# A change to a kernel

A Trainium2 kernel in raw Bass. Each change is traced through the code before it is run; then its result is given, and at the end why.

## The inputs

From the reference program:

~~~python
D_MODEL = 2048
BATCH = 1
SEQ = 256
DEPTH = 1
NUM_MIXERS = 2
EPS = 1e-6
ATT_HEAD_DIM = 64
ATT_Q_HEADS = D_MODEL // ATT_HEAD_DIM
ATT_KV_HEADS = ATT_Q_HEADS // 8
ATT_GROUP = ATT_Q_HEADS // ATT_KV_HEADS
WINDOW = 128
ATT_BLOCK = WINDOW
ROPE_THETA = 10000.0
QKV_WIDTH = (ATT_Q_HEADS + 2 * ATT_KV_HEADS) * ATT_HEAD_DIM
SSM_D_INNER = 2 * D_MODEL
SSM_HEAD_DIM = 64
SSM_HEADS = SSM_D_INNER // SSM_HEAD_DIM
SSM_GROUPS = 8
SSM_HEADS_PER_GROUP = SSM_HEADS // SSM_GROUPS
SSM_STATE = 128
SSM_CONV = 4
SSM_CHUNK = 256
SSM_CONV_DIM = SSM_D_INNER + 2 * SSM_GROUPS * SSM_STATE
SSM_IN_WIDTH = SSM_D_INNER + SSM_CONV_DIM + SSM_HEADS
SSM_NORM_GROUP = SSM_D_INNER // SSM_GROUPS
D_FF = -(-(8 * D_MODEL) // (3 * 256)) * 256
N_ATTN_LAYERS = (DEPTH + NUM_MIXERS - 1) // NUM_MIXERS
N_SSM_LAYERS = DEPTH // NUM_MIXERS
DEPTH_2 = 2
CHUNK = 64
N_A_LAYERS = DEPTH_2 // 2
N_B_LAYERS = DEPTH_2 - N_A_LAYERS
A_INNER = 2 * D_MODEL
A_HEADS = 8
A_DV = A_INNER // A_HEADS
def setup_inputs(seed=0):
    out = dict(first_inputs(seed))
    for name, value in second_inputs(seed + 1).items():
        if name != "x":
            out[name + "_2"] = value
    return out
def setup_inputs(seed=0):
    import zlib
    import numpy as np
    out = dict(_drawn_inputs(seed))
    spreads = {}
    factors = {'mixer_norm': 8.0,
     'ffn_norm': 5.032,
     'attn_q_norm': 8.0,
     'attn_k_norm': 8.0,
     'attn_sinks': 21.608,
     'g_post_2': 23.848,
     'a_conv_b_2': 64.0,
     'a_g_head_2': 31.608,
     'kv_ada_b_2': 17.595,
     'kv_g_2': 37.927,
     'ada_b_2': 6.431,
     'g_pre_2': 5.75,
     'a_conv_w_2': 3.17,
     'b_rel_2': 4.819}
    for name, (base, spread) in spreads.items():
        noise = np.random.default_rng([zlib.crc32(name.encode()), seed]).standard_normal(out[name].shape)
        drawn = base * np.exp(spread * noise) if base else spread * noise
        out[name] = jnp.asarray(drawn.astype(out[name].dtype))
    for name, factor in factors.items():
        out[name] = (out[name] * factor).astype(out[name].dtype)
    return out
~~~

## The kernel

This version passes the check below. Parts that the changes do not touch are left out, as marked.

~~~python
from collections import deque
from contextlib import ExitStack
import numpy as np
import concourse.bass as bass
from concourse import mybir
F32 = mybir.dt.float32
F32R = mybir.dt.float32r
BF16 = mybir.dt.bfloat16
I32 = mybir.dt.int32
ALU = mybir.AluOpType
ACT = mybir.ActivationFunctionType
AX = mybir.AxisListType
D = 2048
# ... lines 14 to 20 left out
CM, CF, CG0, CG1, CKG, CC = 0, 16, 32, 48, 64, 80
# ... lines 22 to 25 left out
CGH = 352
NCOL = 384
RQ, RK, RF, RS, RG = 0, 64, 128, 160, 192
NROW = 208
class Queue:
    def __init__(self, sem):
        self.sem = sem
# ... lines 33 to 35 left out
    def need(self, *marks):
        for m in marks:
            if m is None:
                continue
            if isinstance(m, (list, Marks)):
                self.need(*m)
                continue
            sem, value = m
            if self.seen.get(id(sem), 0) < value:
                self.seen[id(sem)] = value
                self.ops.append(lambda e, s=sem, v=value: e.wait_ge(s, v))
    def do(self, fn, mark=True):
        if not mark:
            self.ops.append(fn)
            return None
        self.count += 1
        self.ops.append(lambda e, s=self.sem: fn(e).then_inc(s, 1))
        return (self.sem, self.count)
    def last(self):
        return (self.sem, self.count) if self.count else None
# ... lines 56 to 58 left out
class Marks(list):
    pass
def build(nc, A, out):
    ctx = ExitStack()
    with ctx:
        def sb(name, shape, dt=F32):
            return ctx.enter_context(nc.sbuf_tensor(name, shape, dt))
        def sem(name):
            return ctx.enter_context(nc.semaphore(name))
# ... lines 68 to 70 left out
        XTH = sb("XTH", [128, 16, 256], F32R)
        XTL = sb("XTL", [128, 16, 256], F32R)
        YTH = sb("YTH", [128, 16, 256], F32R)
        YTL = sb("YTL", [128, 16, 256], F32R)
        X = sb("X", [128, 2, 2048])
        YA = sb("YA", [128, 2, 2048])
        GG = sb("GG", [128, 2048])
        AR = sb("AR", [128, 8576])
        ident = sb("ident", [128, 128])
# ... lines 80 to 84 left out
        cols = sb("cols", [128, NCOL])
        mods = sb("mods", [128, 6, 16])
        SC = sb("SC", [128, 16])
# ... lines 88 to 90 left out
        SQ = sb("SQ", [128, 512], BF16)
        ZG = sb("ZG", [128, 2, 512])
        PS = [ctx.enter_context(nc.psum_tensor(f"PS{i}", [128, 512], F32)) for i in range(8)]
        Gb = [[PS[0], PS[1]], [PS[2], PS[3]]]
# ... lines 95 to 101 stand in the diff
        s_wg = sem("s_wg")
        s_z = sem("s_z")
        s_out = sem("s_out")
        def ar(off, *shape):
            n = int(np.prod(shape))
            v = AR[:, off:off + n]
            if len(shape) == 1:
                return v
            names = "abcd"[:len(shape)]
            return v.rearrange(f"p ({' '.join(names)}) -> p {' '.join(names)}",
                               **{k: s for k, s in zip(names, shape)})
# ... lines 113 to 117 left out
        def bank():
            for k in range(4):
                i = (tnext[0] + k) % 4
                if not tbusy[i]:
                    tnext[0] = (i + 1) % 4
                    tbusy[i] = True
                    pe.need(tfree[i])
                    return i, Tb[i]
            raise AssertionError("no work bank")
        def give(i, *marks):
            tbusy[i] = False
            tfree[i] = Marks(marks)
        gfree = [[None, None], [None, None]]
        def setup():
# ... lines 132 to 135 left out
            def sel(ap, op, fill, base, pat, cm):
                return pool.do(lambda e: e.affine_select(out=ap, in_=ap, compare_op=op, fill=fill, base=base,
                                                         pattern=pat, channel_multiplier=cm))
# ... lines 139 to 141 left out
            sel(mcT[:], ALU.is_ge, NEG, 0, [[1, 128]], -1)
            for c in (0, 256):
                s = mband[0:64, c + 64:c + 128]
                pool.do(lambda e, s=s: e.memset(s, NEG))
# ... lines 146 to 158 stand in the diff
            for ch in (4, 0, 1, 2, 3):
                items += [("G", "qkv", A["qkv"][ch, kp]) for kp in range(8)]
        def split_order(src, ks, nk0):
# ... lines 162 to 182 left out
        for h in range(8):
            for c in range(4):
                src = A["aqk"][h] if c == 0 else A["avoz"][8 * (c - 1) + h]
                items += [("G", "ain", src[k]) for k in range(8)]
            if h % 4 == 3:
                o = split_order("aout", list(range(8)), 6)
                items += [("G", "aout", A["aout"][c, k + 8 * (h // 4)]) for c, k in o]
        n_second = len(items)
# ... lines 191 to 197 stand in the diff
        COLS = {VSH0: 0, VSC0: 1, VSHK: 2, VSCK: 3, VSH1: 4, VSC1: 5}
        def vec_items(v):
            name, c0 = {VSH0: ("ada0", 0), VSC0: ("ada0", 4), VGT0: ("ada0", 8), VSHK: ("kada", 0),
                        VSCK: ("kada", 4), VSH1: ("ada1", 0), VSC1: ("ada1", 4), VGT1: ("ada1", 8)}[v]
# ... lines 202 to 232 left out
        def emit_dma(i):
# ... lines 234 to 241 left out
            sp.do(lambda e, src=src: e.dma_start(dst, src).then_inc(s_w[s], 16), False)
# ... lines 243 to 297 left out
        modmark = {}
# ... lines 299 to 327 left out
        active = []
        def step():
            for gen in list(active):
                if next(gen, "end") == "end":
                    active.remove(gen)
# ... lines 333 to 338 stand in the diff
        m_sc = [None]
# ... lines 340 to 350 left out
        def unit(TH, TL, kts, par, first, last, ready):
# ... lines 352 to 356 left out
            if first:
                pe.need(gfree[par][0], gfree[par][1])
# ... lines 359 to 364 stand in the diff
                    s0 = first and j == 0
                    s1 = last and j == len(kts) - 1
# ... lines 367 to 370 left out
                    fin = j == len(kts) - 1 and t == 1
# ... lines 372 to 380 left out
        def chunk(TH, TL, ready, nk=8):
            par = cidx[0] % 2
            cidx[0] += 1
            for k in range(nk):
                m = unit(TH, TL, (2 * k, 2 * k + 1), par, k == 0, k == nk - 1, ready)
            chunkmark[par] = m
            return par, m
        def outproj(ready, nk, evac, tail=()):
            n0 = nk - 2
            pars = []
            for c in (0, 1):
                par = cidx[0] % 2
                cidx[0] += 1
# ... lines 394 to 400 stand in the diff
                evac(c, pars[c], m)
            for c in (2, 3):
                par, m = chunk(YTH, YTL, ready, nk)
                evac(c, par, m)
        ytready = [None] * 16
        xtready = [None] * 16
        def T_hl(i, p, kts, TH, TL, ready, scale=None, m=None):
            act.need(m)
            for j, kt in enumerate(kts):
                src, h = p[:, 256 * j:256 * j + 256], TH[:, kt]
                sc = 1.0 if scale is None else scale(kt)
                mh = act.do(lambda e, src=src, h=h, sc=sc: e.activation(h, src, ACT.Copy, scale=sc))
            dve.need(mh)
            for j, kt in enumerate(kts):
                src, h, l = p[:, 256 * j:256 * j + 256], TH[:, kt], TL[:, kt]
                if scale is None:
                    ml = dve.do(lambda e, src=src, h=h, l=l: e.tensor_tensor(l, src, h.bitcast(F32), ALU.subtract))
                else:
                    ml = dve.do(lambda e, src=src, h=h, l=l, sc=scale(kt): e.scalar_tensor_tensor(
# ... lines 420 to 426 stand in the diff
            pool.need(m, mconst)
            w = tmp.shape[1]
            return pool.do(lambda e: e.tensor_tensor(dst, tmp, nhalf[:, 0:w], ALU.pow))
        ssx = st[:, 0:8]
        ssy = st[:, 8:16]
        rst = st[:, 16:18]
        rtmp = st[:, 18:20]
        red = st[:, 20:22]
# ... lines 435 to 490 stand in the diff
                    else:
                        last = act.do(lambda e, src=src, o=o, s=scale(kt), bi=bias(kt): e.activation(
# ... lines 493 to 507 stand in the diff
            act.need(m, act.last())
            return act.do(lambda e: e.activation(o, xs, ACT.Square, accum_out=ssx[:, 4 * t + c:4 * t + c + 1]))
        ssmarks = []
        def evac_add(c, par, m, sq):
            dve.need(m)
            for t in range(2):
                xs, p = X[:, t, 512 * c:512 * c + 512], Gb[par][t][:, :]
                md = dve.do(lambda e, xs=xs, p=p: e.tensor_tensor(xs, xs, p, ALU.add))
# ... lines 516 to 525 stand in the diff
        TWO_PI = 2.0 * np.pi
# ... lines 527 to 537 left out
        def rotary():
# ... lines 539 to 542 left out
            for dst, quarter in ((ssn, 0.0), (csn, 0.25)):
                chain(lambda e, q=quarter: e.tensor_scalar(nn, ang, 1.0 / TWO_PI, q, ALU.mult, ALU.add))
                chain(lambda e: e.tensor_scalar(nn, nn, MAGIC, -MAGIC, ALU.add, ALU.add))
                src = ang
                for c in parts:
                    chain(lambda e, c=c, src=src: e.scalar_tensor_tensor(out=rr, in0=nn, scalar=-c, in1=src,
                                                                         op0=ALU.mult, op1=ALU.add))
                    src = rr
# ... lines 551 to 555 left out
            for Ct, St, g in ((CGq, SGq, RQ), (CGk, SGk, RK)):
                for t in range(2):
                    g1, g2 = rows[:, g:g + 32], rows[:, g + 32:g + 64]
                    for o, a, b, sgn in ((Ct[:, t, 0:32], csn, g1, 1.0), (Ct[:, t, 32:64], csn, g2, 1.0),
                                         (St[:, t, 0:32], ssn, g2, -1.0), (St[:, t, 32:64], ssn, g1, 1.0)):
# ... lines 561 to 571 stand in the diff
            q = COLS[v]
            return lambda kt: mods[:, q, kt:kt + 1]
        dve.need(mx_cols)
# ... lines 575 to 580 stand in the diff
        KD = ar(2560, 4, 2, 64)
        QS = ar(3072, 2, 512)
        RT = ar(4096, 512)
# ... lines 584 to 590 stand in the diff
            o = u * 96 + f * 8
            return SMT[:, o:o + n]
        kready = [None]
        def rope(bk, n, Ct, St, t, dst, marks):
# ... lines 595 to 605 left out
        def head_rstd(bk, n, u, m):
            s = SQ2[:, 0:64 * n]
            act.need(m, dve_sq2[0])
            ma = act.do(lambda e: e.activation(s, bk, ACT.Square))
            dve.need(ma)
            m0 = dve.do(lambda e: e.tensor_reduce(sm(u, 0, n), s.rearrange("p (h d) -> p h d", d=64), AX.X, ALU.add))
            dve_sq2[0] = m0
            dve.need(m0)
            m1 = dve.do(lambda e: e.tensor_scalar(sm(u, 1, n), sm(u, 0, n), 1.0 / 64, EPS, ALU.mult, ALU.add))
            pool.need(m1, mconst)
            return ma, pool.do(lambda e: e.tensor_tensor(sm(u, 2, n), sm(u, 1, n), nhalf[:, 0:n], ALU.pow))
        dve_sq2 = [None]
        def kv_work(par, m):
# ... lines 619 to 622 left out
            for t in range(2):
# ... lines 624 to 647 left out
                a1 = act.do(lambda e, bv=bv, t=t: e.activation(KE[0:64, :, 128 * t:128 * t + 128], bv[0:64], ACT.Copy))
                a2 = act.do(lambda e, bv=bv, t=t: e.activation(KO[64:128, :, 128 * t:128 * t + 128], bv[64:128],
                                                               ACT.Copy))
# ... lines 651 to 671 stand in the diff
                i, b = bank()
                pe.need(mq)
                for j in range(4):
                    mt = pe.do(lambda e, j=j, b=b, t=t: e.transpose(b[:, 128 * j:128 * j + 128],
                                                                    QS[:, t, 128 * j:128 * j + 128], ident[:]), j == 3)
                qsfree[t] = mt
                act.need(mt, qtfree[t])
# ... lines 679 to 693 stand in the diff
                for x, h in enumerate(hs):
# ... lines 695 to 701 left out
                mx, ng = sm(u, 5)[:, h0:h0 + nh], sm(u, 6)[:, h0:h0 + nh]
                dve.need(mt)
                m1 = dve.do(lambda e: e.tensor_reduce(mx, b[:, :].rearrange("p (a k) -> p a k", k=w), AX.X, ALU.max))
                dve.need(m1)
# ... lines 706 to 747 stand in the diff
                dve.need(m2)
                m3 = dve.do(lambda e: e.tensor_tensor(sm(u, 10), sm(u, 9), sm(u, 7), ALU.add))
                dve.need(m3)
                m4 = dve.do(lambda e: e.reciprocal(sm(u, 11), sm(u, 10)))
                dve.need(m4, mt, aofree[0])
                m5 = dve.do(lambda e: e.tensor_tensor(AO.rearrange("p (h d) -> p h d", d=64),
                                                      b[:, :].rearrange("p (h d) -> p h d", d=64),
# ... lines 755 to 761 stand in the diff
                    mt = pe.do(lambda e, j=j: e.transpose(b[:, 128 * j:128 * j + 128], AO[:, 128 * j:128 * j + 128],
                                                          ident[:]), j == 3)
                aofree[0] = mt
                act.need(mt)
                h, l = (Y[:, 4 * g:4 * g + 4, 128 * t:128 * t + 128] for Y in (YTH, YTL))
                bv = b[:, :].rearrange("p (a k) -> p a k", a=4)
                mh = act.do(lambda e: e.activation(h, bv, ACT.Copy))
# ... lines 769 to 809 stand in the diff
        MID = ar(5120, 2, 512)
        sgfree = [None, None]
        midfree = [None, None]
        def ffn_mid(slot, pg, mg, pu, mu):
            ms = []
# ... lines 815 to 822 left out
            for t in range(2):
                dve.need(ms[t], mu[0], midfree[t])
# ... lines 825 to 831 stand in the diff
                for j in range(2):
                    for t in range(2):
                        f = 128 * (2 * half + j)
# ... lines 835 to 837 left out
                kts = (4 * slot + 2 * half, 4 * slot + 2 * half + 1)
# ... lines 839 to 844 left out
        for gi, (f0, n) in enumerate(ffn_groups):
            ytfree[0] = gpe[-1]
            last = None
# ... lines 848 to 857 left out
        CV = ar(1024, 4, 256)
        SG = ar(2048, 1024)
# ... lines 860 to 863 left out
        QM = ar(5888, 4, 256)
# ... lines 865 to 874 left out
        WGH = YTH[:, 15].rearrange("p (a b) -> p a b", a=16)
        WGL = YTL[:, 15].rearrange("p (a b) -> p a b", a=16)
        Ut = ar(5120, 128)
        drain()
        while ada:
# ... lines 880 to 897 stand in the diff
        md = dve.do(lambda e: e.tensor_tensor(WGL, WGF, WGH.bitcast(F32), ALU.subtract))
# ... lines 899 to 971 left out
        def mix_head(h, ck):
            par, m = ck[0]
            act.need(m, free["QK"])
            a0 = act.do(lambda e: e.activation(QK[:, 0], Gb[par][0][:, :], ACT.Copy))
# ... lines 976 to 984 stand in the diff
                for j in range(2):
                    for t in range(2):
                        f = 128 * (2 * half + j)
# ... lines 988 to 1010 left out
            ms = act.do(lambda e: e.activation(SG, CV.rearrange("p a b -> p (a b)"), ACT.Sigmoid))
            dve.need(ms, free["QM"])
            mq = dve.do(lambda e: e.tensor_tensor(QM.rearrange("p a b -> p (a b)"), CV.rearrange("p a b -> p (a b)"),
# ... lines 1014 to 1023 left out
            act.need(mt, free["EE"], m_c[0])
# ... lines 1025 to 1032 stand in the diff
                pe.do(lambda e, f=f, b=b: e.matmul(b[:, 0:256], QM[:, 2 + f, 0:128], QM[:, f], start=(f == 0), stop=False), False)
# ... lines 1034 to 1046 left out
            v0 = act.do(lambda e: e.activation(VV[:, 0], Gb[par1][0][:, :], ACT.Copy))
# ... lines 1048 to 1055 stand in the diff
            pe.do(lambda e, b=b: e.matmul(b[:, 1:2], PM[:, 128:256], ones[:, 0:1], start=True, stop=False), False)
            mt = pe.do(lambda e, b=b: e.matmul(b[:, 1:2], PM[:, 256:384], ones[:, 0:1], start=False, stop=True))
            d1, rr1, sn, q1, q2, qr = (hd[:, h, 2 * q:2 * q + 2] for q in range(6))
# ... lines 1059 to 1103 left out
            for t in range(2):
                ms = act.do(lambda e, t=t: e.activation(G1[:, t], Gb[par2][t][:, :], ACT.Sigmoid))
# ... lines 1106 to 1109 left out
            par3, m3 = ck[3]
# ... lines 1111 to 1115 left out
            for t in range(2):
# ... lines 1117 to 1121 left out
                y3 = dve.do(lambda e, t=t, s=s: e.tensor_tensor(G1[:, t], G1[:, t], s, ALU.mult))
# ... lines 1123 to 1129 stand in the diff
                for j in range(2):
                    for t in range(2):
                        f = 128 * (2 * half + j)
# ... lines 1133 to 1136 left out
                base = CGH + 4 * h - 4 * (h % 4)
# ... lines 1138 to 1177 left out
        for h in range(8):
# ... lines 1179 to 1184 left out
            for c in range(1, 4):
                if c == 2 and h:
                    drain([heads[-2]])
# ... lines 1188 to 1192 left out
        drain()
# ... lines 1194 to 1196 left out
        for c, t, md in post():
# ... lines 1198 to 1212 left out
        def to_T(dst, par, m, dfree, done):
            act.need(m, qcfree[0])
            a0 = act.do(lambda e: e.activation(QC[:, 0], Gb[par][0][:, :], ACT.Copy))
# ... lines 1216 to 1223 stand in the diff
                for j in range(2):
                    for t in range(2):
                        f = 128 * (2 * half + j)
# ... lines 1227 to 1230 left out
                ma = act.do(lambda e, b=b, half=half: e.activation(
# ... lines 1232 to 1250 left out
        ready = ytready
        for j in range(4):
            par, m = chunk(YTH, YTL, ready)
            ready = None
            active.append(to_T(KT[:, 4 * j:4 * j + 4], par, m, ymfree, kdone))
# ... lines 1256 to 1262 stand in the diff
        s2free = [None, None]
        p2free = [None, None]
        def load_z(j):
            pool.need(zfree[0])
# ... lines 1267 to 1277 stand in the diff
            smf = lambda hh, f, n=2: sm2[:, 4 * j + hh, f:f + n]
            def score(hh):
                h = 4 * j + hh
                i, b = bank()
# ... lines 1282 to 1308 left out
            def turn(hh):
                i, b = bank()
                s = SSb[hh % 2]
                pe.need(S[hh][0])
                for x in range(3):
                    mt = pe.do(lambda e, x=x: e.transpose(b[:, 128 * x:128 * x + 128], s[:, 128 * x:128 * x + 128],
                                                          ident[:]), x == 2)
                s2free[hh % 2] = mt
                act.need(mt, p2free[hh % 2])
                ma = act.do(lambda e: e.activation(PT2[hh % 2], b[:, 0:384], ACT.Copy))
                give(i, ma)
                Tn[hh] = ma
            def pv(hh):
                h = 4 * j + hh
                i, b = bank()
                pt = PT2[hh % 2]
                pe.need(Tn[hh])
                v = [V2[:, k, 128 * h:128 * h + 128] for k in range(2)]
                pe.do(lambda e: e.matmul(b[:, 0:128], pt[:, 0:128], v[0], start=True, stop=True), False)
# ... lines 1328 to 1334 stand in the diff
                        out=z, in0=b[:, 128 * t:128 * t + 128], scalar=smf(hh, 4 + t, 1), in1=z, op0=ALU.mult,
# ... lines 1336 to 1359 stand in the diff
                for jj in range(2):
                    for t in range(2):
                        f = 128 * (2 * half + jj)
                        o = b[:, 256 * jj + 128 * t:256 * jj + 128 * t + 128]
                        mt = pe.do(lambda e, o=o, t=t, f=f: e.transpose(o, ZG[:, t, f:f + 128], ident[:]),
                                   jj == 1 and t == 1)
                kts = (4 * j + 2 * half, 4 * j + 2 * half + 1)
                act.need(ytfree[0])
# ... lines 1368 to 1387 stand in the diff
        od = out[0].rearrange("(t p) d -> p t d", p=128)
        for c, t, md in post():
            sp.need(md)
            sp.do(lambda e, c=c, t=t: e.dma_start(od[:, t, 512 * c:512 * c + 512],
                                                  X[:, t, 512 * c:512 * c + 512]).then_inc(s_out, 16), False)
# ... lines 1393 to 1395 left out
        def _(e):
            sp.play(e)
        @block.scalar
        def _(e):
            act.play(e)
        @block.vector
        def _(e):
# ... lines 1403 to 1415 left out
def kernel(**inputs):
    import concourse.bacc as bacc
    from concourse.bass_utils import run_bass_kernel_spmd as run
    I = {k: np.asarray(v) for k, v in inputs.items()}
# ... lines 1420 to 1423 left out
    cols = np.concatenate(
        [_col(I["mixer_norm"][0]), _col(I["ffn_norm"][0]), _col(I["g_pre_2"][0]), _col(I["g_pre_2"][1]),
         _col(I["kv_g_2"]), _col(I["c_2"][0]), _col(ab[0, :2048]), _col(ab[0, 2048:4096]), _col(ab[1, :2048]),
         _col(ab[1, 2048:4096]), _col(I["kv_ada_b_2"][:2048]), _col(I["kv_ada_b_2"][2048:])]
        + [_col(I["a_conv_w_2"][0, j]) for j in range(4)] + [_col(I["a_conv_b_2"][0]), _col(I["a_g_head_2"][0])],
        axis=1)
    rows = np.concatenate([I["attn_q_norm"][0], I["attn_k_norm"][0], invf, I["attn_sinks"][0], I["a_gate_b_2"][0]])
# ... lines 1431 to 1439 left out
        "bin": _tiles(I["b_w_in_2"][0]), "bout": _tiles(I["b_w_out_2"][0]), "ada0": _tiles(I["ada_w_2"][0]),
# ... lines 1441 to 1455 left out
~~~

## The check

Each version is built for the chip and then run in the instruction-level simulator with its race detector on. The run must end, and the outputs must be finite and agree with the reference within bounds. A version can fail by a data race, a semaphore race, a deadlock, NaN or inf, wrong values, a read of memory that it has not written, or a refusal by the build. The simulator fills memory that was never written with NaN and refuses most reads of bytes that still belong to an earlier tile. The race detector takes semaphore waits and drains, with what follows from them, as order. Queue order serves between TensorE's matmuls and transposes, except in the row-tile case below; on another engine it does not order a compute instruction's write after an earlier compute instruction's read, whatever the distance. It also counts as data races, when nothing orders them, two engines on one PSUM bank and 32-partition quadrant, reads included; two matmuls from different row tiles of one tiling mode into one bank and quadrant; and two Pool instructions in which different Q7 cores both read or both write the same 16 partitions, the cores being counted from each operand's start partition. A wait on an engine's compute instruction covers its earlier compute instructions. Most reads of SBUF or PSUM bytes last written under another tensor's name are refused, padding included.

## Change 1, to the kernel above

~~~diff
--- before.py
+++ after.py
@@ -95,7 +95,7 @@
         Tb = PS[4:8]
         pe, act, dve, pool, sp = (Queue(sem(n)) for n in ("s_pe", "s_act", "s_dve", "s_pool", "s_sp"))
         s_w = [sem(f"s_w{i}") for i in range(NW)]
-        s_x = sem("s_x")
+        s_x = [sem("s_x0"), sem("s_x1")]
         s_cols = sem("s_cols")
         s_rows = sem("s_rows")
         s_pos = sem("s_pos")
@@ -146,13 +146,17 @@
             pool.need(pool.last())
             pool.do(lambda e: e.tensor_copy(idb[:], ident[:]))
             return pool.last()
-        sp.do(lambda e: e.dma_start(X[:], A["x"][0].rearrange("(t p) d -> p t d", p=128)).then_inc(s_x, 16), False)
+        xd = A["x"][0].rearrange("(t p) d -> p t d", p=128)
+        for q in range(2):
+            cs = slice(1024 * q, 1024 * q + 1024)
+            sp.do(lambda e, q=q, cs=cs: e.dma_start(X[:, :, cs], xd[:, :, cs]).then_inc(s_x[q], 16), False)
         sp.do(lambda e: e.dma_start(cols[:], A["cols"]).then_inc(s_cols, 16), False)
         rows = ar(8368, NROW)
         posi = AR[:, 4418:4420].bitcast(I32)
         sp.do(lambda e: e.dma_start(rows, A["rows"].to_broadcast([128, NROW])).then_inc(s_rows, 16), False)
         sp.do(lambda e: e.dma_start(posi, A["pos"]).then_inc(s_pos, 16), False)
-        mx_x, mx_cols, mx_rows, mx_pos = (s_x, 16), (s_cols, 16), (s_rows, 16), (s_pos, 16)
+        mx_x = [(s_x[0], 16), (s_x[1], 16)]
+        mx_cols, mx_rows, mx_pos = (s_cols, 16), (s_rows, 16), (s_pos, 16)
         mconst = setup()
         items = []
         for name in ("qkv",):
@@ -191,7 +195,7 @@
         for c in range(8):
             items += [("G", "kv", A["kv"][c // 2 + 4 * (c % 2), k]) for k in range(8)]
         for c in range(8):
-            items += [("G", "bin", A["bin"][c // 2 + 4 * (1 - c % 2), k]) for k in range(8)]
+            items += [("G", "bin", A["bin"][c // 2 + 4 * (c % 2), k]) for k in range(8)]
         n_bout = len(items)
         items += [("G", "bout", A["bout"][c, k]) for c, k in split_order("bout", list(range(8)), 6)]
         VSH0, VSC0, VGT0, VSHK, VSCK, VSH1, VSC1, VGT1 = range(8)
@@ -333,6 +337,9 @@
             if ada:
                 if next(ada[0], "end") == "end":
                     ada.popleft()
+        def pause(n):
+            for _ in range(n):
+                yield
         def drain(gens=None):
             while (active if gens is None else [x for x in gens if x in active]):
                 step()
@@ -359,6 +366,8 @@
             m = None
             for j, kt in enumerate(kts):
                 if ready is not None:
+                    while ready[kt] is None:
+                        step()
                     pe.need(ready[kt])
                 for t in range(2):
                     a, b = TH[:, kt, 128 * t:128 * t + 128], TL[:, kt, 128 * t:128 * t + 128]
@@ -394,7 +403,8 @@
                 pars.append(par)
                 for k in range(n0):
                     unit(YTH, YTL, (2 * k, 2 * k + 1), par, k == 0, False, ready)
-            drain(tail)
+            if [w for w in tail if w in active]:
+                drain(tail)
             for c in (0, 1):
                 for k in range(n0, nk):
                     m = unit(YTH, YTL, (2 * k, 2 * k + 1), pars[c], False, k == nk - 1, ready)
@@ -420,7 +430,7 @@
                         out=l, in0=src, scalar=sc, in1=h.bitcast(F32), op0=ALU.mult, op1=ALU.subtract))
                 ready[kt] = Marks([mh, ml])
             give(i, ml)
-        XN = ar(0, 2, 2, 512)
+        XN = ar(0, 4, 2, 512)
         def rstd_of(ss_marks, ss, n, dst, tmp):
             dve.need(ss_marks)
             m = dve.do(lambda e: e.tensor_scalar(tmp, ss, 1.0 / n, EPS, ALU.mult, ALU.add))
@@ -435,56 +445,60 @@
         def reduce_ss(src, marks):
             dve.need(marks)
             return dve.do(lambda e: e.tensor_reduce(red, src.rearrange("p (t c) -> p t c", t=2), AX.X, ALU.add))
-        xnfree = [[None, None], [None, None]]
-        def norm_T(marks, targets):
+        AT = [ar(4096, 4, 2, 256), ar(6144, 4, 2, 256)]
+        atfree = [[None] * 4, [None] * 4]
+        def norm_T(marks, targets, sums=None):
             m = reduce_ss(ssx, marks)
             mr = rstd_of(m, red, D, rst, rtmp)
             act.need(pe.last(), dve.last())
             dve.need(pe.last(), act.last())
-            for c in range(4):
-                b = c % 2
+            def scaled(c):
                 ms = []
                 for t in range(2):
-                    xs, xn, r = X[:, t, 512 * c:512 * c + 512], XN[:, b, t], rst[:, t:t + 1]
+                    xs, xn, r = X[:, t, 512 * c:512 * c + 512], XN[:, c, t], rst[:, t:t + 1]
                     if t == 0:
-                        act.need(mr, xnfree[b][t])
+                        act.need(mr)
                         ms.append(act.do(lambda e, xs=xs, xn=xn, r=r: e.activation(xn, xs, ACT.Copy, scale=r)))
                     else:
-                        dve.need(mr, xnfree[b][t])
+                        dve.need(mr)
                         ms.append(dve.do(lambda e, xs=xs, xn=xn, r=r: e.tensor_scalar(xn, xs, r, None, ALU.mult)))
-                pe.need(ms, mconst)
-                for half in range(2):
-                    i, p = bank()
-                    for j in range(2):
-                        for t in range(2):
-                            f = 128 * (2 * half + j)
-                            o = p[:, 256 * j + 128 * t:256 * j + 128 * t + 128]
-                            src = XN[:, b, t, f:f + 128]
-                            mt = pe.do(lambda e, o=o, src=src: e.transpose(o, src, ident[:]), j == 1 and t == 1)
-                    kts = (4 * c + 2 * half, 4 * c + 2 * half + 1)
-                    affine(i, p, kts, targets, mt)
-                    if half == 1:
-                        xnfree[b] = [mt, mt]
-                step()
-        AT = [ar(2048, 2, 512), ar(3072, 2, 512)]
-        atfree = [[None, None], [None, None]]
-        atn = [0]
-        def affine(i, p, kts, targets, mt):
-            if targets[0][4] is None:
-                TH, TL, ready, scale, _ = targets[0]
-                T_hl(i, p, kts, TH, TL, ready, scale, mt)
-                return
-            b = atn[0] % 2
-            atn[0] += 1
+                return ms
+            def turned(n):
+                c = n // 2
+                i, p = bank()
+                pe.need(xm[c], mconst)
+                for j in range(2):
+                    for t in range(2):
+                        f = 128 * (2 * (n % 2) + j)
+                        o = p[:, 256 * j + 128 * t:256 * j + 128 * t + 128]
+                        src = XN[:, c, t, f:f + 128]
+                        mt = pe.do(lambda e, o=o, src=src: e.transpose(o, src, ident[:]), j == 1 and t == 1)
+                return i, p, mt
+            xm = [scaled(0), scaled(1)]
+            late = []
+            for n in range(8):
+                i, p, mt = turned(n)
+                kts = (2 * n, 2 * n + 1)
+                if targets[0][4] is None:
+                    TH, TL, ready, scale, _ = targets[0]
+                    T_hl(i, p, kts, TH, TL, ready, scale, mt)
+                else:
+                    late.append(shifted(i, p, n, kts, targets, mt))
+                    if n >= 1:
+                        halves(n - 1, targets, late[n - 1])
+                if n % 2 == 1 and len(xm) < 4:
+                    xm.append(scaled(len(xm)))
+            if late:
+                halves(7, targets, late[7])
+        def shifted(i, p, n, kts, targets, mt):
             last = mt
             outs = []
+            b = n % 4
             for q, (TH, TL, ready, scale, bias) in enumerate(targets):
-                tmp = AT[q][:, b]
                 eng = dve if q == 0 else act
-                eng.need(last, atfree[q][b], modmark[VSH0], modmark.get(VSC0), modmark.get(VSHK), modmark.get(VSCK),
-                         modmark.get(VSH1), modmark.get(VSC1))
+                eng.need(last, atfree[q][b], *modmark.values())
                 for j, kt in enumerate(kts):
-                    src, o = p[:, 256 * j:256 * j + 256], tmp[:, 256 * j:256 * j + 256]
+                    src, o = p[:, 256 * j:256 * j + 256], AT[q][:, b, j]
                     if q == 0:
                         last = dve.do(lambda e, src=src, o=o, s=scale(kt), bi=bias(kt): e.tensor_scalar(
                             o, src, s, bi, ALU.mult, ALU.add))
@@ -493,15 +507,18 @@
                             o, src, ACT.Identity, scale=s, bias=bi))
                 outs.append(last)
             give(i, last)
+            return outs
+        def halves(n, targets, outs):
+            b = n % 4
             for q, (TH, TL, ready, scale, bias) in enumerate(targets):
-                tmp = AT[q][:, b].rearrange("p (k n) -> p k n", k=2)
-                h, l = TH[:, kts[0]:kts[0] + 2], TL[:, kts[0]:kts[0] + 2]
+                tmp = AT[q][:, b]
+                h, l = TH[:, 2 * n:2 * n + 2], TL[:, 2 * n:2 * n + 2]
                 act.need(outs[q])
                 mh = act.do(lambda e, h=h, tmp=tmp: e.activation(h, tmp, ACT.Copy))
                 dve.need(mh)
                 ml = dve.do(lambda e, h=h, l=l, tmp=tmp: e.tensor_tensor(l, tmp, h.bitcast(F32), ALU.subtract))
                 atfree[q][b] = ml
-                for kt in kts:
+                for kt in (2 * n, 2 * n + 1):
                     ready[kt] = Marks([mh, ml])
         def square_x(c, t, m):
             xs, o = X[:, t, 512 * c:512 * c + 512], SQ[:]
@@ -516,10 +533,12 @@
                 gfree[par][t] = md
                 if sq:
                     ssmarks.append(square_x(c, t, md))
-        act.need(mx_x)
         for c in range(4):
-            for t in range(2):
-                ssmarks.append(square_x(c, t, mx_x))
+            ssmarks.append(square_x(c, 0, mx_x[c // 2]))
+            xs, o = X[:, 1, 512 * c:512 * c + 512], ar(512 * c, 512)
+            dve.need(mx_x[c // 2])
+            ssmarks.append(dve.do(lambda e, o=o, xs=xs, c=c: e.tensor_tensor_reduce(o, xs, xs, 1.0, 0.0, ALU.mult, ALU.add,
+                                                                   ssx[:, 4 + c:5 + c])))
         CGq, SGq, CGk, SGk = (ar(7616 + 128 * i, 2, 64) for i in range(4))
         ang, nn, rr, ssn, csn = (ar(4096 + 64 * i, 2, 32) for i in range(5))
         posf = ar(4416, 2)
@@ -561,11 +580,6 @@
                         dve.do(lambda e, o=o, a=a[:, t], b=b, s=sgn: e.scalar_tensor_tensor(
                             out=o, in0=a, scalar=s, in1=b, op0=ALU.mult, op1=ALU.mult))
             return dve.last()
-        act.need(mx_cols)
-        m_sc[0] = act.do(lambda e: e.activation(SC[:], cols[:, CC:CC + 16], ACT.Silu))
-        m_rot = rotary()
-        nsink = ar(8128, 32)
-        m_ns = dve.do(lambda e: e.tensor_scalar(nsink, rows[:, RS:RS + 32], -1.0, None, ALU.mult))
         def col(c0):
             return lambda kt: cols[:, c0 + kt:c0 + kt + 1]
         def mod(v):
@@ -575,6 +589,10 @@
         act.need(mx_cols)
         norm_T(ssmarks, [(XTH, XTL, xtready, col(CM), None)])
         ssmarks.clear()
+        m_sc[0] = act.do(lambda e: e.activation(SC[:], cols[:, CC:CC + 16], ACT.Silu))
+        m_rot = rotary()
+        nsink = ar(8128, 32)
+        m_ns = dve.do(lambda e: e.tensor_scalar(nsink, rows[:, RS:RS + 32], -1.0, None, ALU.mult))
         V1 = ar(0, 2, 256)
         KE = ar(512, 4, 256)
         KO = ar(1536, 4, 256)
@@ -584,7 +602,8 @@
         SQ2 = ar(4608, 512)
         QT = ar(5120, 2, 4, 128)
         PB = ar(6144, 2, 512)
-        PT1 = [YA[:, 0, 0:512], YA[:, 0, 512:1024]]
+        PT1 = [YA[:, 0, 0:512], YA[:, 0, 512:1024], YA[:, 0, 1536:2048]]
+        PBL = [PB[:, 0], PB[:, 1], YA[:, 1, 1024:1536]]
         AO = YA[:, 0, 1024:1536]
         SMT = YA[:, 1, :]
         def sm(u, f, n=8):
@@ -651,21 +670,28 @@
                 give(i, a2)
                 kready[0] = Marks([a2, m_zero, mv])
                 yield
-        pfree = [None, None]
-        ptfree = [None, None]
+        pfree = [None] * 3
+        ptfree = [None] * 3
         qsfree = [None, None]
         qtfree = [None, None]
         aofree = [None]
-        def attn_group(g, par, m):
+        qready = {}
+        def attn_q(g, par, m):
             qm = [None, None]
+            qs = [None, None]
             for t in range(2):
                 p = Gb[par][t]
                 u = 4 * t + g
-                ma, mr = head_rstd(p[:, :], 8, 4 * t + g, m)
+                ma, mr = head_rstd(p[:, :], 8, u, m)
                 dve.need(qsfree[t])
                 mb, mq = rope(p[:, :], 8, CGq, SGq, t, QS[:, t], (ma, m_rot))
                 gfree[par][t] = mb
-                yield
+                qs[t] = (mq, mr)
+                yield
+            for t in range(2):
+                u = 4 * t + g
+                mq, mr = qs[t]
+                yield from pause(2)
                 dve.need(mr)
                 dve.do(lambda e, u=u: e.tensor_scalar(sm(u, 3), sm(u, 2), 0.125, None, ALU.mult))
                 ms = dve.do(lambda e, u=u: e.tensor_scalar(sm(u, 4), sm(u, 2), -0.125, None, ALU.mult))
@@ -679,15 +705,17 @@
                 ma = act.do(lambda e, t=t, b=b: e.activation(QT[:, t].rearrange("p a b -> p (a b)"), b[:, :],
                                                              ACT.Copy))
                 give(i, ma)
-                qm[t] = Marks([ma, ms])
-                yield
+                qready[g, t] = Marks([ma, ms])
+        def attn_all():
             units = [(0, (0, 1, 2, 3)), (0, (4, 5, 6, 7)), (1, (0, 1)), (1, (2, 3)), (1, (4, 5)), (1, (6, 7))]
-            es, tr, ob = {}, {}, {}
-            def score(n):
+            es, tr, ob, fin = {}, {}, {}, {}
+            def score(N):
+                g, n = N // 6, N % 6
                 t, hs = units[n]
+                pb = PBL[N % 3]
                 w = 128 * (1 + t)
                 i, b = bank()
-                pe.need(qm[t], kready[0])
+                pe.need(qready[g, t], kready[0])
                 msk = mrow[:, 128 - 128 * t:256].unsqueeze(1).to_broadcast([128, len(hs), w])
                 pe.do(lambda e: e.matmul(b[:, :].rearrange("p (a k) -> p a k", k=w), idb[:], msk,
                                          start=True, stop=False), False)
@@ -706,42 +734,47 @@
                 m2 = dve.do(lambda e: e.tensor_tensor(ng, mx, sm(u, 4)[:, h0:h0 + nh], ALU.mult))
                 dve.need(m2, m_ns)
                 m3 = dve.do(lambda e: e.tensor_tensor(ng, ng, nsink[:, 8 * g + h0:8 * g + h0 + nh], ALU.min))
-                act.need(m3, pfree[n % 2])
+                act.need(m3, pfree[N % 3])
                 for x, h in enumerate(hs):
                     ma = act.do(lambda e, x=x, h=h: e.activation(
-                        PB[:, n % 2, w * x:w * x + w], b[:, w * x:w * x + w], ACT.Exp, scale=sm(u, 3)[:, h:h + 1],
+                        pb[:, w * x:w * x + w], b[:, w * x:w * x + w], ACT.Exp, scale=sm(u, 3)[:, h:h + 1],
                         bias=sm(u, 6)[:, h:h + 1], accum_out=sm(u, 7)[:, h:h + 1]))
                 give(i, ma)
-                es[n] = ma
-            def turn(n):
+                es[N] = ma
+            def turn(N):
                 i, b = bank()
-                pe.need(es[n])
+                pb, pt = PBL[N % 3], PT1[N % 3]
+                pe.need(es[N])
                 for x in range(4):
-                    mt = pe.do(lambda e, x=x: e.transpose(b[:, 128 * x:128 * x + 128],
-                                                          PB[:, n % 2, 128 * x:128 * x + 128], ident[:]), x == 3)
-                pfree[n % 2] = mt
-                dve.need(mt, ptfree[n % 2])
-                md = dve.do(lambda e: e.tensor_copy(PT1[n % 2], b[:, :]))
-                give(i, md)
-                tr[n] = md
-            def pv(n):
+                    mt = pe.do(lambda e, x=x: e.transpose(b[:, 128 * x:128 * x + 128], pb[:, 128 * x:128 * x + 128],
+                                                          ident[:]), x == 3)
+                pfree[N % 3] = mt
+                act.need(mt, ptfree[N % 3])
+                ma = act.do(lambda e: e.activation(pt, b[:, :], ACT.Copy))
+                give(i, ma)
+                tr[N] = ma
+            def pv(N):
+                g, n = N // 6, N % 6
                 t, hs = units[n]
-                if t not in ob:
-                    ob[t] = bank()
-                _, b = ob[t]
-                pe.need(tr[n])
+                pt = PT1[N % 3]
+                if (g, t) not in ob:
+                    ob[g, t] = bank()
+                _, b = ob[g, t]
+                pe.need(tr[N])
                 for x, h in enumerate(hs):
                     o = b[:, 64 * h:64 * h + 64]
                     for k in range(1 + t):
-                        mt = pe.do(lambda e, x=x, k=k, o=o: e.matmul(
-                            o, PT1[n % 2][:, 128 * (x * (1 + t) + k):128 * (x * (1 + t) + k) + 128],
-                            V1[:, k, 64 * g:64 * g + 64], start=(k == 0), stop=(k == t)), True)
-                ptfree[n % 2] = mt
-                return mt
-            def finish(t, mt):
+                        q = 128 * (x * (1 + t) + k)
+                        mt = pe.do(lambda e, q=q, k=k, o=o: e.matmul(o, pt[:, q:q + 128],
+                                                                     V1[:, k, 64 * g:64 * g + 64], start=(k == 0),
+                                                                     stop=(k == t)))
+                ptfree[N % 3] = mt
+                if n in (1, 5):
+                    active.append(out_T(g, t, finish(g, t, mt)))
+            def finish(g, t, mt):
                 u = 4 * t + g
-                i, b = ob[t]
-                dve.need(es[1 if t == 0 else 5])
+                i, b = ob[g, t]
+                dve.need(es[6 * g + (1 if t == 0 else 5)])
                 m1 = dve.do(lambda e: e.tensor_tensor(sm(u, 8), sm(u, 6), rows[:, RS + 8 * g:RS + 8 * g + 8], ALU.add))
                 act.need(m1)
                 m2 = act.do(lambda e: e.activation(sm(u, 9), sm(u, 8), ACT.Exp))
@@ -755,7 +788,8 @@
                                                       sm(u, 11).unsqueeze(2).to_broadcast([128, 8, 64]), ALU.mult))
                 give(i, m5)
                 return m5
-            def out_T(t, m5):
+            def out_T(g, t, m5):
+                yield from pause(3)
                 i, b = bank()
                 pe.need(m5)
                 for j in range(4):
@@ -769,41 +803,38 @@
                 dve.need(mh)
                 ml = dve.do(lambda e: e.tensor_tensor(l, bv, h.bitcast(F32), ALU.subtract))
                 give(i, ml)
-                for j in range(4):
+                for j in range(4 * t):
                     ytready[4 * g + j] = Marks([mh, ml])
-            fin = {}
-            for s in range(10):
-                if s >= 4:
-                    mt = pv(s - 4)
-                    if s == 5:
-                        fin[0] = finish(0, mt)
-                    if s == 7:
-                        out_T(0, fin[0])
-                    if s == 9:
-                        fin[1] = finish(1, mt)
-                if 2 <= s < 8:
-                    turn(s - 2)
-                if s < 6:
-                    score(s)
-                yield
-            yield
-            out_T(1, fin[1])
-            yield
+            sn = tn = pn = k = 0
+            at = {}
+            last = -9
+            while pn < 24:
+                if pn < tn and k >= at["t", pn] + 3:
+                    pv(pn)
+                    pn += 1
+                if tn < sn and tn < pn + 3 and k >= at["s", tn] + 4:
+                    turn(tn)
+                    at["t", tn] = k
+                    tn += 1
+                if sn < 24 and sn < tn + 3 and k >= last + 2 and (sn // 6, 1) in qready:
+                    score(sn)
+                    at["s", sn] = last = k
+                    sn += 1
+                k += 1
+                yield
         par, m = chunk(XTH, XTL, xtready)
         prev = kv_work(par, m)
         active.append(prev)
-        def after(first, then):
-            while first in active:
-                yield
-            yield from then
+        main = attn_all()
         for g in range(4):
             par, m = chunk(XTH, XTL, None)
-            if g >= 1:
+            if g == 0:
                 drain([prev])
-            w = after(prev, attn_group(g, par, m))
-            active.append(w)
-            prev = w
-        outproj(ytready, 8, lambda c, par, m: evac_add(c, par, m, True), [prev])
+            q = attn_q(g, par, m)
+            active.append(q)
+            if g == 0:
+                active.append(main)
+        outproj(ytready, 8, lambda c, par, m: evac_add(c, par, m, True))
         norm_T(ssmarks, [(XTH, XTL, xtready, col(CF), None)])
         ssmarks.clear()
         SGT = ar(4096, 2, 512)
@@ -825,7 +856,7 @@
                 mm.append(dve.do(lambda e, t=t: e.tensor_tensor(MID[:, t], SGT[:, t], Gb[pu[0]][t][:, :], ALU.mult)))
                 gfree[pu[0]][t] = mm[-1]
                 sgfree[t] = mm[-1]
-            yield
+            yield from pause(5)
             for half in range(2):
                 i, b = bank()
                 pe.need(mm)
@@ -880,18 +911,19 @@
             if next(ada[0], "end") == "end":
                 ada.popleft()
         pool.need(act.last(), dve.last(), pe.last())
-        WGF = ar(3584, 16, 16)
-        pool.do(lambda e: e.dma_start(ar(3584, 256), A["agate"]).then_inc(s_wg, 16), False)
-        mu0 = pool.do(lambda e: e.memset(Ut, 1.0))
-        pool.need(mu0)
-        m_ut = pool.do(lambda e: e.affine_select(out=Ut, in_=Ut, compare_op=ALU.is_ge, fill=0.0, base=0,
-                                                 pattern=[[1, 128]], channel_multiplier=-1))
+        WGF = ar(6144, 16, 16)
+        pool.do(lambda e: e.dma_start(ar(6144, 256), A["agate"]).then_inc(s_wg, 16), False)
         m_n0 = pool.do(lambda e: e.memset(nsel, 0.0))
         pool.need(m_n0)
         m_ns2 = pool.do(lambda e: e.affine_select(out=nsel, in_=nsel, compare_op=ALU.not_equal, fill=-1.0, base=0,
                                                   pattern=[[-1, 8], [0, 128]], channel_multiplier=1))
         norm_T(ssmarks, [(XTH, XTL, xtready, mod(VSC0), mod(VSH0))])
         ssmarks.clear()
+        pool.need(dve.last(), act.last())
+        mu0 = pool.do(lambda e: e.memset(Ut, 1.0))
+        pool.need(mu0)
+        m_ut = pool.do(lambda e: e.affine_select(out=Ut, in_=Ut, compare_op=ALU.is_ge, fill=0.0, base=0,
+                                                 pattern=[[1, 128]], channel_multiplier=-1))
         act.need((s_wg, 16))
         ma = act.do(lambda e: e.activation(WGH, WGF, ACT.Copy))
         dve.need(ma)
@@ -976,9 +1008,7 @@
             dve.need(m, free["QK"])
             a1 = dve.do(lambda e: e.tensor_copy(QK[:, 1], Gb[par][1][:, :]))
             gfree[par] = [a0, a1]
-            yield
-            yield
-            lastcv = None
+            yield from pause(4)
             for half in range(2):
                 i, b = bank()
                 pe.need(a0, a1)
@@ -1025,8 +1055,7 @@
             act.do(lambda e, b=b: e.activation(EE[:, 0:256], b[:, 0:256], ACT.Exp, bias=gc[:, 0, h:h + 1]))
             me = act.do(lambda e, b=b: e.activation(EE[:, 256:384], b[:, 256:384], ACT.Exp, bias=gc[:, 1, h:h + 1]))
             give(i, me)
-            yield
-            yield
+            yield from pause(4)
             i, b = bank()
             pe.need(mq)
             for f in range(2):
@@ -1048,8 +1077,7 @@
             dve.need(m1, free["VV"])
             v1 = dve.do(lambda e: e.tensor_copy(VV[:, 1], Gb[par1][1][:, :]))
             gfree[par1] = [v0, v1]
-            yield
-            yield
+            yield from pause(4)
             i, b = bank()
             pe.need(mp, v0, v1, m_thr[0])
             pe.do(lambda e, b=b: e.matmul(b[:, 0:1], PM[:, 0:128], ones[:, 0:1], start=True, stop=True), False)
@@ -1123,7 +1151,7 @@
                 yield
             free["VV"] = y3
             free["SG"] = y3
-            yield
+            yield from pause(5)
             for half in range(2):
                 i, b = bank()
                 pe.need(y3)
@@ -1216,8 +1244,7 @@
             dve.need(m, qcfree[0])
             a1 = dve.do(lambda e: e.tensor_copy(QC[:, 1], Gb[par][1][:, :]))
             gfree[par] = [a0, a1]
-            yield
-            yield
+            yield from pause(4)
             for half in range(2):
                 i, b = bank()
                 pe.need(a0, a1)
@@ -1256,7 +1283,7 @@
             par, m = chunk(YTH, YTL, None)
             active.append(v_work(j, par, m))
         ytfree[0] = gpe[-1]
-        ZS = [None]
+        ZS = [None] * 4
         zfree = [None]
         q4free = [None]
         zsrc = A["zt"]
@@ -1267,11 +1294,11 @@
             for x in range(4):
                 pool.do(lambda e, x=x, j=j: e.dma_start(ZB[:, x], zsrc[4 * j + x]).then_inc(s_z, 16), False)
         zgfree = [None]
-        def z_work(par, m):
+        def z_work(j, par, m):
             act.need(m, zgfree[0])
             for t in range(2):
                 gfree[par][t] = act.do(lambda e, t=t: e.activation(ZG[:, t], Gb[par][t][:, :], ACT.Silu))
-            ZS[0] = act.last()
+            ZS[j] = act.last()
             yield
         def band_group(j, qdone):
             S, Tn = {}, {}
@@ -1328,7 +1355,7 @@
                 pe.do(lambda e: e.matmul(b[:, 128:256], pt[:, 128:256], v[0], start=True, stop=False), False)
                 mt = pe.do(lambda e: e.matmul(b[:, 128:256], pt[:, 256:384], v[1], start=False, stop=True))
                 p2free[hh % 2] = mt
-                dve.need(mt, S[hh][1], ZS[0])
+                dve.need(mt, S[hh][1], ZS[j])
                 for t in range(2):
                     z = ZG[:, t, 128 * hh:128 * hh + 128]
                     m = dve.do(lambda e, t=t, z=z: e.scalar_tensor_tensor(
@@ -1336,24 +1363,22 @@
                         op1=ALU.mult))
                 give(i, m)
                 return m
-            my = None
-            for s in range(10):
-                if s % 2 == 0 and s < 8:
-                    score(s // 2)
-                if s % 2 == 1 and 3 <= s:
-                    turn(s // 2 - 1)
-                yield
-                if s >= 4 and s % 2 == 0:
-                    my = pv(s // 2 - 2)
-                    yield
-            yield
+            for s in range(20):
+                if s >= 8 and s % 4 == 0:
+                    while ZS[j] is None:
+                        yield
+                    pv(s // 4 - 2)
+                if s >= 5 and (s - 5) % 4 == 0:
+                    turn((s - 5) // 4)
+                if s % 4 == 0 and s < 16:
+                    score(s // 4)
+                yield
             yield from tail(j, pv)
         def tail(j, pv):
             my = pv(3)
             if j < 3:
                 load_z(j + 1)
-            yield
-            yield
+            yield from pause(4)
             for half in range(2):
                 i, b = bank()
                 pe.need(my)
@@ -1368,20 +1393,21 @@
                 T_hl(i, b, kts, YTH, YTL, ytready, None, mt)
                 yield
             zgfree[0] = mt
+        zfree[0] = Marks([dve.last(), act.last(), pe.last()])
         load_z(0)
         prev = None
         for j in range(4):
             par, m = chunk(XTH, XTL, xtready if j == 0 else None)
-            if prev is not None:
-                drain([prev])
-            active.append(z_work(par, m))
-            par, m = chunk(XTH, XTL, None)
             qd = []
             def both(j=j, par=par, m=m, qd=qd):
                 yield from to_T(Q4, par, m, q4free[0], qd)
                 yield from band_group(j, qd)
+            if prev is not None:
+                drain([prev])
             prev = both()
             active.append(prev)
+            par, m = chunk(XTH, XTL, None)
+            active.append(z_work(j, par, m))
         ggfree[0] = None
         outproj(ytready, 8, lambda c, par, m: evac_y(c, par, m, 2), [prev])
         drain()
~~~

### Trace

1. The hunks in order:
 - `s_x` becomes two semaphores, and X loads in two column halves.
 - "bin" item order changes to `c // 2 + 4 * (c % 2)`.
 - `pause` is added. `unit` steps while `ready[kt] is None`. `outproj` drains conditionally.
 - XN grows to AR 0..4096. AT moves to 4096..6144 and 6144..8192, with four slots each. `norm_T` splits into `scaled`, `turned`, `shifted` and `halves`.
 - The t=1 squares move to DVE, with scratch in AR 0..2048.
 - SC, rotary and nsink move behind the first norm.
 - PT1, PBL, pfree and ptfree go to three slots. Attention splits into `attn_q` and one `attn_all`.
 - WGF moves to AR 6144. The Ut setup moves behind its norm.
 - Pauses lengthen, `lastcv = None` goes, and the band loop is re-timed with ZS per j.

2. X load. Could a half be read before it lands? Each semaphore gets one DMA of 16. Square c waits `mx_x[c // 2]`, so c=0,1 wait on columns 0..1023 and c=2,3 on 1024..2047. `need` accepts lists, so a left-out `need(mx_x)` would still work. Closed.

3. Squares. The column is `ssx[:, 4 + c:5 + c]`, which is `4 * t + c` at t=1. Scratch c occupies 512c..512c+512, distinct per trip, and posi at 4418 lies outside. ACT later overwrites the scratch with XN[:, c, 0]. `act.need(pe.last(), dve.last())` and `mr` precede that write. DVE's own writes to XN wait on `mr`, a Pool mark that follows the DVE reduce. Operands are fp32 in SBUF, legal for DVE.

4. First norm. The buffers are XN[:, 0] to XN[:, 3], each written once, so dropping `xnfree` loses no reuse wait. `xm` starts with 0 and 1; n=1 appends 2 and n=3 appends 3. n=4 reads xm[2] and n=6 reads xm[3], both present. The target has no bias, so `T_hl` gives the bank and AT is untouched. Rotary then uses 4096..4418, outside XN. Its posi was not overwritten, and CG at 7616..8128 and nsink at 8128..8160 are written afterwards. `m_sc[0]` is set before the first `step()`, because `norm_T` no longer steps.

5. Biased norms. Slot b = n % 4: `halves(n - 1)` runs after `shifted(n)`, and n=4 reuses slot 0, whose `atfree` came from halves(0) at n=1. That DVE mark also covers the ACT read through `dve.need(mh)`. With two targets, ACT waits for DVE's `last` before reading the same bank, so the two engines do not meet there. Does AT[1] at 6144..8192 destroy CG or nsink? The printed biased norms come after attention, and rows start at 8368. Closed.

6. WGF at 6144..6400 lies beyond the single target's AT[0], and its DMA follows `pool.need(act.last(), dve.last(), pe.last())`. Ut at 5120..5248 does lie in AT[0]. Its memset now comes after `norm_T` and `pool.need(dve.last(), act.last())`. QM at 5888..6912 overlaps WGF. The printed readers `ma` and `md` precede the heads, whose QM write waits on `ms`; the lines joining `md` to that chain are left out. `nsel`'s place is also left out.

7. Attention pacing. Does `attn_q(g + 1)` rewrite QT[:, t] while scores of g are still unemitted? attn_q's first two steps run the ropes, two pauses follow, t=0 transposes on step 5 and t=1 on step 7. Scores then go two steps apart, so six scores take ten steps from first to last. With two steps per unit a chunk gives 16: group 0 scores at steps 7 to 17, while QT t=1 for g=1 is rewritten at step 16+7=23. Order holds. With one step per unit the rewrite would come at step 15, before score 5 at 17. The lines with the `step()` call in `unit` are left out. The score spacing and the 20-step band loop across two chunks fit 16 per chunk.

8. Triple slots. Score N is at 2N, turn at 2N+4, pv at 2N+7. Turn N reuses PT1[N % 3] after pv(N-3) at 2N+1, which set `ptfree`. Score N reuses PBL after turn(N-3) at 2N-2, which set `pfree`. The third slots are YA[:, 0, 1536:2048] and YA[:, 1, 1024:1536]. Printed sm use for u up to 7 ends at 7*96+96=768, below 1024, and AO ends at 1536. Closed.

9. AO is single and `out_T` sets `aofree` only after `pause(3)`, four steps after `finish`. Within a group, the two finishes are eight steps apart. Across groups, the 16-step pace puts score 5 at step 17 and score 6 at 24, so pv(5) and pv(7) are nine apart. The transpose is emitted first.

10. `for j in range(4 * t)` marks nothing at t=0 and all four at t=1. Those ACT and DVE marks cover the earlier t=0 writes. `unit` steps until they exist, so outproj cannot read YT early; `attn_all` always advances. One bank is held for `ob` and the rest are given within a step, so four banks suffice among the printed users.

11. Band. Items now deliver q first (index 0..3), then z, and the loop runs `to_T(Q4...)` on the first chunk and `z_work` on the second: consistent. pv runs at s=8, 12, 16 and then in the tail; turns at 5, 9, 13, 17; scores at 0, 4, 8, 12. SSb and PT2 reuse each follow their release. `while ZS[j] is None: yield` guards z, and `zgfree` is set before z_work(j) because the previous generator was drained. `load_z(0)` now waits on DVE, ACT and PE.

12. Longer pauses in `mix_head` come before the VV evacuation of `par1`, whose bank pair the chunk after next reuses. It must be emitted within roughly two chunks; intermediate yields are left out. No printed line uses `lastcv`.

13. No fault follows from the printed lines. The riskiest new access is `attn_q`'s rewrite of QT against late scores; the spacing `k >= last + 2` and `(sn // 6, 1) in qready` close it at 16 steps per chunk. The forecast is a pass, with wrong values or a race from trace-order slips as the remaining risk.

Verdict before the run: it passes the check (chance of passing: 72 in 100).

### Result

The version passed the check.

## Why change 1 passed

A near version read memory that it had not written, or went out of bounds:

~~~text
RuntimeError: Attempt to read data for sbuf tensor YTH (id: 11) accessed memory that's uninitialized
~~~

From that version to this one:

~~~diff
--- before.py
+++ after.py
@@ -367,4 +367,6 @@
             for j, kt in enumerate(kts):
                 if ready is not None:
+                    while ready[kt] is None:
+                        step()
                     pe.need(ready[kt])
                 for t in range(2):
@@ -402,5 +404,5 @@
                 for k in range(n0):
                     unit(YTH, YTL, (2 * k, 2 * k + 1), par, k == 0, False, ready)
-            if tail is None or [w for w in tail if w in active]:
+            if [w for w in tail if w in active]:
                 drain(tail)
             for c in (0, 1):
@@ -802,5 +804,5 @@
                 ml = dve.do(lambda e: e.tensor_tensor(l, bv, h.bitcast(F32), ALU.subtract))
                 give(i, ml)
-                for j in range(4):
+                for j in range(4 * t):
                     ytready[4 * g + j] = Marks([mh, ml])
             sn = tn = pn = k = 0
@@ -833,5 +835,5 @@
             if g == 0:
                 active.append(main)
-        outproj(ytready, 8, lambda c, par, m: evac_add(c, par, m, True), None)
+        outproj(ytready, 8, lambda c, par, m: evac_add(c, par, m, True))
         norm_T(ssmarks, [(XTH, XTL, xtready, col(CF), None)])
         ssmarks.clear()
~~~

The weakest place is the hand-over from `attn_all` to `outproj`. `outproj` emits its first units while generators are still filling YTH and YTL. Each unit reads both halves, `for t in range(2)`, but `out_T(g, t, m5)` fills one half per call. Two lines keep this right. `while ready[kt] is None: step()` runs the generators until a mark exists. `for j in range(4 * t)` marks nothing at t=0 and all four tiles at t=1. The t=1 marks come later on ACT and DVE, and by the check's rule a wait on an engine's compute instruction covers its earlier compute instructions.

The near version lacked both. There `need` passes over a `None` mark by its own code, and `range(4)` published a mark when only t=0 was filled. Its message names an uninitialized read of YTH. The message does not name the tile or half; a later group's t=1 half, or a whole tile, is likely. If the left-out step call gives 16 steps per chunk, group 2's t=0 marks appear about step 53, its t=1 write about 61, and the first read of its tiles about 56, so a non-None test alone would have let that read through (not run). The rule that decides is the check's: no read of memory not written.

The trace in hindsight. The forecast was right. Step 10 decided it: "marks nothing at t=0 and all four at t=1", with `unit` stepping until the marks exist, closes exactly the read that the near version got wrong. Step 13 ranks the QT rewrite as riskiest; the near run puts the danger at the YTH read instead. Steps 7 and 9 recount correctly (transposes on steps 5 and 7, score 6 at 24) but rest on an assumed 16 steps per chunk, whose line is left out; step 6 leaves the WGF and QM chain open, and step 12 the yields and `lastcv`. The pass settles these for the checker, not for a chip.

To carry over. When a consumer is emitted while generators still produce its input, check that a missing mark makes emission step on rather than skip the wait, and that the mark is published only after the last part the consumer reads.
